# A change to a kernel

A Trainium2 kernel in raw Bass. Each change is traced through the code before it is run; then its result is given, and at the end why.

## The inputs

From the reference program:

~~~python
D_MODEL = 1024
BATCH = 1
SEQ = 512
DEPTH = 1
MIX_WIDTH = D_MODEL
ATTN_WIDTH = MIX_WIDTH // 2
SSM_WIDTH = MIX_WIDTH - ATTN_WIDTH
HEAD_DIM = 64
N_HEADS = ATTN_WIDTH // HEAD_DIM
DILATED_BRANCHES = ((128, 1), (512, 4), (2048, 16))
BLOCK = 128
SSM_GROUP = 16
N_SSM_GROUPS = SSM_WIDTH // SSM_GROUP
STATE_DIM = 64
D_FF = 2816
IN_WIDTH = 3 * ATTN_WIDTH + SSM_WIDTH
NORM_EPS = 1e-6
DT_MIN = 1e-3
DT_MAX = 1e-1
DEPTH_2 = 2
D_MIX = D_MODEL
D_POOL = D_MIX // 2
D_HGRN = D_MIX - D_POOL
POOL_WINDOWS = (2, 4, 8, 16)
N_POOL_GROUPS = len(POOL_WINDOWS)
POOL_GROUP_DIM = D_POOL // N_POOL_GROUPS
HGRN_HEADS = 4
HGRN_HEAD_DIM = D_HGRN // HGRN_HEADS
CHUNK = 64
D_IN = D_POOL + 4 * D_HGRN
D_FF_2 = ((8 * D_MODEL // 3 + 127) // 128) * 128
ALPHA = (2.0 * DEPTH_2) ** 0.25
BETA = (8.0 * DEPTH_2) ** -0.25
LN_EPS = 1e-5
RMS_EPS = 1e-6
_drawn_inputs = setup_inputs
def setup_inputs(seed=0):
    out = dict(first_inputs(seed))
    for name, value in second_inputs(seed + 1).items():
        if name != "x":
            out[name + "_2"] = value
    return out
def setup_inputs(seed=0):
    import zlib
    import numpy as np
    out = dict(_drawn_inputs(seed))
    spreads = {}
    factors = {'a_re': 64.0,
     'b_glu': 8.0,
     'ffn2_post_g': 3.235,
     'pool_scale_2': 8.0,
     'hgrn_norm_g_2': 24.543,
     'b_re': 2.845,
     'b_im': 2.882,
     'c_re': 2.846,
     'c_im': 2.725}
    for name, (base, spread) in spreads.items():
        noise = np.random.default_rng([zlib.crc32(name.encode()), seed]).standard_normal(out[name].shape)
        drawn = base * np.exp(spread * noise) if base else spread * noise
        out[name] = __import__('jax').numpy.asarray(drawn.astype(out[name].dtype))
    for name, factor in factors.items():
        out[name] = (out[name] * factor).astype(out[name].dtype)
    return out
~~~

## The kernel

This version passes the check below. Parts that the changes do not touch are left out, as marked.

~~~python
import math
import concourse.bass as bass
from concourse import mybir
P = 128
T = 512
D = 1024
KD = D // P
NF = 2816 // P
F32 = mybir.dt.float32
F32R = mybir.dt.float32r
U8 = mybir.dt.uint8
ALU = mybir.AluOpType
ACT = mybir.ActivationFunctionType
AX_X = mybir.AxisListType.X
MUL, ADD, SUB = ALU.mult, ALU.add, ALU.subtract
ALPHA = 4.0 ** 0.25
NR = 3
NH = 3
# ... lines 19 to 30 left out
def stream_plan():
# ... lines 32 to 37 left out
    def ffn_in(gate, up, base):
        for j in range(0, NF, 2):
            groups((gate, gate, up, up), (j, j + 1, base + j, base + j + 1))
# ... lines 41 to 58 left out
class Queue:
    def __init__(self, sem):
        self.sem = sem
        self.ops = []
        self.n = 0
    def __call__(self, fn, *waits, sig=True):
        self.ops.append((waits, fn, sig))
# ... lines 66 to 68 left out
        return (self.sem, self.n)
def flat(waits):
    for w in waits:
        if w is None:
            continue
        if isinstance(w, list):
            yield from flat(w)
        else:
            yield w
def run_queue(eng, queue):
    seen = {}
    for waits, fn, sig in queue.ops:
        need = {}
        for sem, value in flat(waits):
            if value > max(seen.get(id(sem), 0), need.get(id(sem), (None, 0))[1]):
                need[id(sem)] = (sem, value)
        for key, (sem, value) in need.items():
            eng.wait_ge(sem, value)
            seen[key] = value
        ins = fn(eng)
        if sig is True:
# ... lines 90 to 96 stand in the diff
    ds = [nc.alloc_semaphore(f"ds{i}") for i in range(NR)]
    dx = [nc.alloc_semaphore(f"dx{i}") for i in range(4)]
    pe, act, dve, pool = (Queue(sem[n]) for n in ("pe", "act", "dve", "pool"))
    sp = Queue(None)
    top = [1152]
    def at(name, shape, dt, offset=None):
        size = math.prod(shape[1:]) * (1 if dt == U8 else 4)
        if offset is None:
# ... lines 105 to 107 left out
    X = at("X", [P, KD, T], F32)
    Hh = at("Hh", [P, KD, T], F32R)
    Hl = at("Hl", [P, KD, T], F32R)
# ... lines 111 to 114 left out
    msk = at("msk", [P, 8, P], U8)
    ones = at("ones", [P, P], F32)
    epsc = at("epsc", [P, 4], F32)
    gh = at("gh", [P, 16], F32)
    rcol = at("rcol", [P, 48], F32)
    hcol = at("hcol", [P, 32], F32)
    small = at("small", [P, 64], F32)
    acc = at("acc", [P, T], F32)
    zsum = at("zsum", [P, T], F32)
    Rb = at("Rb", [P, T], F32)
    MUb = at("MUb", [P, T], F32)
    tmp = [at(f"tmp{i}", [P, T], F32) for i in range(5)]
    dgt = at("dgt", [P, 4, P], F32)
    sq = at("sq", [P, T], F32)
# ... lines 129 to 133 left out
    arena = top[0]
# ... lines 135 to 142 left out
    Ah, _ = ar("Ah", [P, NF, T], F32R)
    Al, _ = ar("Al", [P, NF, T], F32R)
    Y, _ = ar("Y", [P, KD, T], F32)
    cur[0] = arena
    Qf, _ = ar("Qf", [P, 4, T], F32)
    Kf, _ = ar("Kf", [P, 4, T], F32)
    Vt, _ = ar("Vt", [P, 4, T], F32)
# ... lines 150 to 154 left out
    Gre, _ = ar("Gre", [P, 16, 9, 16], F32)
    Gim, _ = ar("Gim", [P, 16, 9, 16], F32)
    Wri, o_wr = ar("Wri", [P, 2, 16, 8, 16], F32)
    W3, _ = ar("W3", [P, 32, P], F32, o_u2)
    yh, _ = ar("yh", [P, 4, T], F32R, o_u2)
    yl, _ = ar("yl", [P, 4, T], F32R, o_u2 + 8192)
    yg, _ = ar("yg", [P, 4, T], F32, o_up)
    Kr, _ = ar("Kr", [P, 32, P], F32, o_w1)
    Y2, _ = ar("Y2", [P, 8, T], F32, o_w1)
    FS, _ = ar("FS", [P, 64, 2, 16], F32, o_wr)
    XS, _ = ar("XS", [P, 64, 2, 16], F32, o_wr + 8192)
    Wt, _ = ar("Wt", [P, 16, 8, 16], F32, o_pt)
    Gt, _ = ar("Gt", [P, 16, 9, 16], F32, o_wr)
    cur[0] = arena
    QP, _ = ar("QP", [P, 4, T], F32)
    KS, _ = ar("KS", [P, 4, T], F32)
    FT, _ = ar("FT", [P, 4, T], F32)
    TT, _ = ar("TT", [P, 4 * T], F32)
    V2, _ = ar("V2", [P, 4, T], F32)
    Sc, _ = ar("Sc", [P, 4, 4, T], F32)
    Sg, _ = ar("Sg", [P, 4, T], F32)
    Oh, _ = ar("Oh", [P, 4, T], F32)
    U3, _ = ar("U3", [P, 4, 16 + T], F32)
    PA, _ = ar("PA", [P, 2, 16 + T], F32)
    Dp, Cn = zsum, MUb
    bank_t = [nc.alloc_psum_tensor(f"bank{i}", [P, T], F32) for i in range(8)]
    bfree = [[] for _ in range(8)]
    bnext = [0]
    def bank():
        while bfree[bnext[0] % 8] is None:
            bnext[0] += 1
        i = bnext[0] % 8
        bnext[0] += 1
        w = bfree[i]
        bfree[i] = None
        return i, bank_t[i], w
    def c(name, i=None, n=1):
        a, b = COLS[name]
        return cst[:, a:b] if i is None else cst[:, a + i:a + i + n]
    ident = c("ident")
    def mm(out, lhsT, rhs, start, stop, *waits, sig=False, skip=False):
        return pe(lambda e: e.matmul(out, lhsT, rhs, start=start, stop=stop, skip_group_check=skip),
                  *waits, sig=sig)
    def tr(out, in_, idn, *waits, sig=False):
        return pe(lambda e: e.transpose(out, in_, idn), *waits, sig=sig)
    def A(out, in_, func, *waits, **kw):
        return act(lambda e: e.activation(out, in_, func, **kw), *waits)
    def tt(q, out, a, b, op, *waits):
        return q(lambda e: e.tensor_tensor(out, a, b, op), *waits)
    def ts(q, out, a, s1, s2, op0, op1, *waits):
        if op1 is None:
            return q(lambda e: e.tensor_scalar(out, a, s1, None, op0), *waits)
        return q(lambda e: e.tensor_scalar(out, a, s1, s2, op0, op1), *waits)
    def stt(out, a, s, b, op0, op1, *waits, **kw):
        return dve(lambda e: e.scalar_tensor_tensor(out, a, s, b, op0, op1, **kw), *waits)
    def f32(ap):
        return ap.bitcast(F32)
# ... lines 212 to 217 left out
    def prep(u):
        if u >= n_units:
            return
        r, h = u % NR, u % NH
        hi = A(whi[:, h, :], wraw[:, r, :], ACT.Copy, (ds[r], 16 * (u // NR + 1)), unit_used.get(u - NH))
        lo_done[u] = tt(dve, wlo[:, h, :], wraw[:, r, :], f32(whi[:, h, :]), SUB, hi)
        load(u + NR)
# ... lines 225 to 232 left out
    def mm3(out, sh, sl, mh, ml, start, stop, waits, unit, sig=False):
        mm(out, sh, mh, start, False, *waits)
# ... lines 235 to 239 left out
    def gemm_group(mh, ml, hw):
        banks = [bank() for _ in range(4)]
        for k in range(KD):
            for i in range(4):
                hi, lo, w, unit = wtile()
# ... lines 245 to 248 left out
    def gemm_tokens(toks, hw):
        banks = [bank() for _ in range(4)]
        for k in range(KD):
            hi, lo, w, unit = wtile(4)
            for m in range(4):
                out = banks[m][1][:, :]
                ww = [w, hw[k], banks[m][2] if k == 0 else None]
                mm(out, toks(Hh, k, m), hi, k == 0, False, *ww)
                mm(out, toks(Hl, k, m), hi, False, False)
                last = k == KD - 1
                t = mm(out, toks(Hh, k, m), lo, False, last, sig=m == 3 and (last or unit is not None))
            if unit is not None:
                unit_used[unit] = t
        return [b[0] for b in banks], t
    def gemm_row(nk, mh, ml, mw, mid=None):
        i, b, w0 = bank()
        for k in range(nk):
            hi, lo, w, unit = wtile()
            t = mm3(b[:, :], hi, lo, mh[:, k, :], ml[:, k, :], k == 0, k == nk - 1,
                    [w, mw[k], w0 if k == 0 else None], unit, sig=k == nk - 1)
            if mid is not None:
                mid(k)
        return i, t
    for k in range(0, KD, 2):
        sp(lambda e, k=k: e.dma_start(X[:, k:k + 2, :], x_d[:, k:k + 2, :]), sig=dx[k // 2])
        if k == 0:
            sp(lambda e: e.dma_start(cst[:, :], cst_d), sig=sem["s_cst"])
    for u in range(NR):
        load(u)
    sp(lambda e: e.dma_start(tmp[4][:, :], s5_d[:, 0, :]), sig=sem["s_s5"])
    sp(lambda e: e.dma_start(MUb[:, :], s5_d[:, 1, :]), sig=sem["s_s5"])
    sp(lambda e: e.dma_start(Y[:, 0:2, :], msk_d), sig=sem["s_msk"])
    cst_in = (sem["s_cst"], 16)
    ones_in = pool(lambda e: e.memset(ones[:, :], 1.0))
# ... lines 283 to 298 stand in the diff
            lo = tt(dve, Hl[:, k, :], src, f32(Hh[:, k, :]), SUB, hi, ready, state["h_used"])
        else:
# ... lines 301 to 370 stand in the diff
        for j in range(0, NF, 2):
# ... lines 372 to 484 stand in the diff
        a_re, a_im, ldt = c("a_re"), c("a_im"), c("log_dt")
        def S(i):
            return sp5[:, i, :]
        s5_in = (sem["s_s5"], 32)
        seq = [None]
        def v(fn):
            seq[0] = dve(fn, seq[0], cst_in)
            return seq[0]
        def vtt(o, a, b, op):
            return v(lambda e: e.tensor_tensor(o, a, b, op))
        def vts(o, a, s1, s2, op0, op1=None):
            if op1 is None:
                return v(lambda e: e.tensor_scalar(o, a, s1, None, op0))
            return v(lambda e: e.tensor_scalar(o, a, s1, s2, op0, op1))
        def vstt(o, a, s, b, op0, op1):
# ... lines 500 to 511 stand in the diff
        vstt(S(5), S(4), -c1, S(2), MUL, ADD)
# ... lines 513 to 521 stand in the diff
        def PW(i, m):
            return pw[:, i, m, :]
        v(lambda e: e.memset(PW(0, 0), 1.0))
        v(lambda e: e.memset(PW(1, 0), 0.0))
        vtt(PW(0, 1), S(3), S(9), MUL)
        vtt(PW(1, 1), S(3), S(8), MUL)
        for m in range(2, 9):
            vtt(S(10), PW(0, m - 1), PW(0, 1), MUL)
            vtt(S(11), PW(1, m - 1), PW(1, 1), MUL)
            vtt(PW(0, m), S(10), S(11), SUB)
# ... lines 532 to 537 stand in the diff
            vts(PW(4, m), PW(1, 7 - m), 1.0, None, MUL)
        vts(M8[:, 0, 0:16], PW(0, 8), 1.0, None, MUL)
# ... lines 540 to 545 stand in the diff
        vtt(S(11), S(11), S(12), ADD)
        v(lambda e: e.reciprocal(S(12), S(11)))
        vtt(S(13), S(10), a_re, MUL)
        vtt(S(14), PW(1, 1), a_im, MUL)
        vtt(S(13), S(13), S(14), ADD)
        vtt(S(13), S(13), S(12), MUL)
        vtt(S(14), PW(1, 1), a_re, MUL)
# ... lines 553 to 572 stand in the diff
            return pw[:, i, 0:n, :].rearrange("p m a -> p a m").unsqueeze(3).to_broadcast([P, 16, n, 16])
        def chans(ap, n):
            return ap.unsqueeze(2).to_broadcast([P, 16, n, 16])
        seq = [af]
        def p(o, a, b, op):
            for pr in range(0, 16, 4):
                last = pool(lambda e, pr=pr: e.tensor_tensor(o[:, pr:pr + 4], a[:, pr:pr + 4], b[:, pr:pr + 4], op),
                            *seq)
            seq[0] = last
# ... lines 582 to 587 left out
        p(wre, wre, Wt[:, :, :, :], SUB)
        p(wim, rr, bi, MUL)
        p(Wt[:, :, :, :], ri, br, MUL)
        w_in = p(wim, wim, Wt[:, :, :, :], ADD)
        return w_in
    def s5_big2(w1_read):
        def powers(i, n):
            return pw[:, i, 0:n, :].rearrange("p m a -> p a m").unsqueeze(3).to_broadcast([P, 16, n, 16])
        seq = [[w1_read, state["arena"]]]
        def p(o, a, b, op):
            for pr in range(0, 16, 4):
                last = pool(lambda e, pr=pr: e.tensor_tensor(o[:, pr:pr + 4], a[:, pr:pr + 4], b[:, pr:pr + 4], op),
                            *seq)
            seq[0] = last
            return last
        cr = MUb[:, 0:256].rearrange("p (a b) -> p a b", b=16).unsqueeze(2).to_broadcast([P, 16, 9, 16])
        ci = MUb[:, 256:512].rearrange("p (a b) -> p a b", b=16).unsqueeze(2).to_broadcast([P, 16, 9, 16])
        gr, gi, gt = Gre[:, :, :, :], Gim[:, :, :, :], Gt[:, :, :, :]
        p(gr, powers(0, 9), cr, MUL)
        p(gt, powers(1, 9), ci, MUL)
        p(gr, gr, gt, SUB)
# ... lines 609 to 619 stand in the diff
            e = A(U2[:, :, m, :], b[:, :].rearrange("p (g n) -> p g n", n=16), ACT.Copy, t, rc, state["arena"],
                  scale=rcol[:, 4 + m:5 + m])
            bfree[banks[m]] = [e]
            u2.append(e)
        banks, t = gemm_group(Hh, Hl, hw)
        qk = []
        for i in range(4):
            e = stt(Qf[:, i, :], bank_t[banks[i]][:, :], 0.125, Rb[:, :], MUL, MUL, t, rb, state["arena"])
            bfree[banks[i]] = [e]
            qk.append(e)
        ups = []
        for q in range(8):
            i, b, w0 = bank()
            for s in range(4):
                t = tr(b[0:64, s * P:(s + 1) * P], U2[:, 4 * q + s, :, :], ident, u2, w0, cst_in, sig=s == 3)
            src = b[0:64, :].rearrange("p (g j s) -> p g j s", g=4, s=2)
            e1 = A(Up[0:64, 4 * q:4 * q + 4, :], src[:, :, :, 0], ACT.Copy, t, state["arena"])
            e2 = A(Up[64:128, 4 * q:4 * q + 4, :], src[:, :, :, 1], ACT.Copy, t, state["arena"])
            bfree[i] = [e2]
            ups.append(e2)
        u2_read = t
        banks, t = gemm_group(Hh, Hl, hw)
        for i in range(4):
            e = tt(dve, Kf[:, i, :], bank_t[banks[i]][:, :], Rb[:, :], MUL, t, rb, state["arena"])
            bfree[banks[i]] = [e]
            qk.append(e)
        state["Rb_used"] = e
        w1 = []
        for q in range(8):
            i, b, w0 = bank()
            for s in range(4):
                t = tr(b[:, s * P:(s + 1) * P], Wri[:, s % 2, 2 * q + s // 2, :, :], ident, w_in, w0, cst_in,
                       sig=s == 3)
            for s in range(2):
                src = b[:, s * 256:(s + 1) * 256].rearrange("p (r g q) -> p g r q", r=2, g=2)
# ... lines 655 to 663 left out
        banks, t = gemm_tokens(lambda h, k, m: h[:, k, m * P:(m + 1) * P], hw)
# ... lines 665 to 674 left out
        for q in range(4):
# ... lines 676 to 682 left out
            for g2 in range(2):
                for ri in range(2):
                    dst = FS[64 * g2:64 * g2 + 64, :, ri, 4 * q:4 * q + 4].rearrange("p j a -> p a j")
                    src = v4[64 * ri:64 * ri + 64, :, g2, :]
# ... lines 687 to 712 left out
        for m in range(8):
            sp(lambda en, m=m: en.dma_start(W3[16 * m:16 * m + 16, :, 16 * m:P], Kr[0:16, :, 0:P - 16 * m]), e, w3z,
               sig=sem["s_w3"])
        w3_in = (sem["s_w3"], 16 * 8)
        sp(lambda en: en.dma_start(Dp[:, :], att_d[:, 0, :]), state["zsum_used"], sig=sem["s_att"])
        sp(lambda en: en.dma_start(Cn[:, :], att_d[:, 1, :]), g_in, sig=sem["s_att"])
        att_in = (sem["s_att"], 32)
# ... lines 720 to 723 left out
        for j in range(63):
            xj = XS[:, j, :, :].rearrange("p a b -> p (a b)").unsqueeze(1).to_broadcast([P, 2, 32])
            a = pool(lambda e, xj=xj: e.tensor_tensor(st, xj, M, MUL), xw, fs, s5_in, sx)
            b_ = pool(lambda e, j=j: e.tensor_tensor(XS[:, j + 1, :, :], st[:, :, 0:16], FS[:, j, :, :], ADD), a)
            xw = pool(lambda e, j=j: e.tensor_tensor(XS[:, j + 1, :, :], XS[:, j + 1, :, :], st[:, :, 16:32], ADD), b_)
        state["small_used"] = xw
        def s5_out():
            y2 = []
            for q in range(8):
# ... lines 733 to 742 left out
                src = b[0:64, :].rearrange("p (s t n) -> p s t n", s=4, t=8)
# ... lines 744 to 753 left out
            for cb in range(4):
# ... lines 755 to 761 left out
                hi = A(yh[:, cb, :], yg[:, cb, :], ACT.Copy, g, mats_read)
                lo = tt(dve, yl[:, cb, :], yg[:, cb, :], f32(yh[:, cb, :]), SUB, hi, mats_read)
                yw.append([hi, lo])
            return yw
        def head(h):
# ... lines 767 to 770 left out
            for tb in range(4):
# ... lines 772 to 776 left out
                s1 = stt(s[:, 0:n], Dp[:, T - n:T], -slope, b[:, 0:n], MUL, ADD, t, att_in, state["tmp"][tb % 2])
# ... lines 778 to 795 left out
            if h % 2 == 0:
                state["ob"] = bank()
            i, b, w0 = state["ob"]
            for sb in range(4):
                t = mm(b[r, sb * P:T], Vt[:, sb, 64 * h:64 * h + 64], PT[:, sb, sb * P:T], sb == 0, sb == 3, vt, ptw, w0,
# ... lines 801 to 804 left out
            hi = A(Hh[:, hb, :], b[:, :], ACT.Copy, t, state["h_used"])
            lo = tt(dve, Hl[:, hb, :], b[:, :], f32(Hh[:, hb, :]), SUB, hi, state["h_used"])
            bfree[i] = [hi, lo]
            return [hi, lo]
        mw = []
        for h in range(HEADS):
            m = head(h)
            if m:
                mw.append(m)
            if h == 5:
                yw = s5_out()
        for nb in range(4):
            i, t = gemm_row(4, yh, yl, yw)
            s = A(tmp[nb][:, :], bank_t[i][:, :], ACT.Sigmoid, t, state["tmp"][nb], cst_in, bias=c("b_glu", nb))
            bfree[i] = [s]
            m = tt(dve, tmp[nb][:, :], tmp[nb][:, :], yg[:, nb, :], MUL, s)
            hi = A(Hh[:, 4 + nb, :], tmp[nb][:, :], ACT.Copy, m, state["h_used"])
            lo = tt(dve, Hl[:, 4 + nb, :], tmp[nb][:, :], f32(Hh[:, 4 + nb, :]), SUB, hi, state["h_used"])
            state["tmp"][nb] = lo
            mw.append([hi, lo])
        state["zsum_used"] = state["MUb_used"] = lo
        state["arena"] = [t, lo]
# ... lines 827 to 836 stand in the diff
        banks, t = gemm_group(Hh, Hl, hw)
        ft, ks = [], []
        for h in range(4):
            b = bank_t[banks[h]]
            s = A(FT[:, h, :], b[:, :], ACT.Sigmoid, t, af)
            s2 = A(KS[:, h, :], b[:, :], ACT.Sigmoid, t, af, scale=-1.0)
            bfree[banks[h]] = [s2]
            ft.append(ts(dve, FT[:, h, :], FT[:, h, :], hcol[:, 8 + 4 * l + h:9 + 4 * l + h],
                         hcol[:, 4 * l + h:4 * l + h + 1], MUL, ADD, s, lb_in))
            ks.append(ts(dve, KS[:, h, :], KS[:, h, :], hcol[:, 8 + 4 * l + h:9 + 4 * l + h], None, MUL, None, s2, lb_in))
        banks, t = gemm_group(Hh, Hl, hw)
        qp = []
        for h in range(4):
            e = A(QP[:, h, :], bank_t[banks[h]][:, :], ACT.Copy, t, af, scale=P ** -0.5)
            bfree[banks[h]] = [e]
            qp.append(e)
# ... lines 853 to 855 left out
        cur = {"q": qp, "k": ks, "t": [ft], "T": fflat, "toff": 0, "used": None, "sw": []}
        def decays(n):
            if n == 0:
                return
            if n == 1:
                cur["q"] = [tt(dve, flat4, flat4, fflat, MUL, cur["q"], ft, cur["used"])]
                return
            m = n // 2
            nb = 4 * T // n
# ... lines 865 to 875 left out
        def level(li):
            decays(LEVELS[li])
            sw = []
            for h in range(4):
# ... lines 880 to 886 left out
                src = b[:, :].rearrange("p (i t) -> p i t", i=4)
# ... lines 888 to 914 left out
        banks, t = gemm_tokens(lambda h, k, m: h[:, k, m * P:(m + 1) * P], hw)
# ... lines 916 to 922 left out
        banks, t = gemm_group(Hh, Hl, hw)
# ... lines 924 to 930 left out
        banks, t = gemm_group(Hh, Hl, hw)
        h_used = t
# ... lines 933 to 938 left out
        mw = [None] * KD
        pw_ = []
        pa = None
        for g in range(4):
            w = 2 << g
            src, sw_ = U3[:, g, :], ug[g]
            d = 1
            n = 0
            while d < w:
                dst = PA[:, n % 2, :]
                sw_ = tt(pool, dst[:, 16:16 + T], src[:, 16:16 + T], src[:, 16 - d:16 - d + T], ADD, sw_, zp, pa)
                src = dst
# ... lines 951 to 954 left out
            e1 = stt(p_[:, :], last[:, 16:16 + T], 1.0 / w, U3[:, g, 16:16 + T], MUL, SUB, sw_, state["tmp"][g])
            e2 = tt(dve, tmp[4][:, 0:16], last[:, 16:32], c("rcount", 16 * g, 16), MUL, sw_, cst_in, state["tmp"][4])
            e3 = tt(dve, p_[:, 0:16], tmp[4][:, 0:16], U3[:, g, 16:32], SUB, e2, e1)
            pa = e2
            state["tmp"][4] = e3
            hi = A(Hh[:, g, :], p_[:, :], ACT.Copy, e3, h_used)
            lo = tt(dve, Hl[:, g, :], p_[:, :], f32(Hh[:, g, :]), SUB, hi, h_used)
            state["tmp"][g] = lo
            pw_.append([hi, lo])
        level(5)
        level(6)
        for g in range(4):
            i, b, w0 = bank()
            hi, lo, w, unit = wtile()
            t = mm3(b[:, :], hi, lo, Hh[:, g, :], Hl[:, g, :], True, True, [w, pw_[g], w0], unit, sig=True)
            sc = c("pool_scale", 4 * l + g)
            hi = A(Hh[:, g, :], b[:, :], ACT.Copy, t, scale=sc)
            lo = stt(Hl[:, g, :], b[:, :], sc, f32(Hh[:, g, :]), MUL, SUB, hi)
            bfree[i] = [hi, lo]
            mw[g] = [hi, lo]
# ... lines 975 to 978 left out
        i0, b0, wb = bank()
        for h in range(4):
            i, b, w0 = bank()
            for m in range(4):
                t = mm(b[:, m * P:T], V2[:, m, h * P:(h + 1) * P], Sc[:, h, m, m * P:T], m == 0, m == 3, vt, cur["sw"],
                       cur["far"], w0, sig=m == 3)
# ... lines 985 to 991 stand in the diff
              bias=epsc[:, 0:1])
        bfree[i0] = [s]
        r = dve(lambda e: e.reciprocal(rcol[:, 0:16], small[:, 0:16]), s, state.get("rcol_used"))
# ... lines 995 to 1002 stand in the diff
            hi = A(Hh[:, 4 + h, :], tmp[h][:, :], ACT.Copy, e, h_used)
            lo = tt(dve, Hl[:, 4 + h, :], tmp[h][:, :], f32(Hh[:, 4 + h, :]), SUB, hi, h_used)
            state["tmp"][h] = lo
            mw[4 + h] = [hi, lo]
        state["arena"] = [lo, t]
# ... lines 1008 to 1050 stand in the diff
        hw = ffn_2(hw, 3 * l + 2, last=l == 1)
    assert pos[0] == n_units * 8, (pos[0], n_units)
    sp(lambda e: e.wait_ge(sem["s_out"], 16 * KD), sig=False)
    with nc.Block() as block:
        @block.sync
        def _(eng):
            run_queue(eng, sp)
# ... lines 1058 to 1086 left out
def kernel(**inputs):
# ... lines 1088 to 1112 left out
    def cols(v, n):
        return v.reshape(n, P).T
# ... lines 1115 to 1151 left out
~~~

## The check

Each version is built for the chip and then run in the instruction-level simulator with its race detector on. The run must end, and the outputs must be finite and agree with the reference within bounds. A version can fail by a data race, a semaphore race, a deadlock, NaN or inf, wrong values, a read of memory that it has not written, or a refusal by the build. The simulator fills memory that was never written with NaN and refuses most reads of bytes that still belong to an earlier tile.

## Change 1, to the kernel above

~~~diff
--- before.py
+++ after.py
@@ -90,7 +90,7 @@
             ins.then_inc(queue.sem, 1)
         elif sig:
             ins.then_inc(sig, 16)
-def build(nc, x_d, w_d, cst_d, s5_d, att_d, msk_d, out_d, taps=None):
+def build(nc, x_d, w_d, cst_d, s5_d, att_d, msk_d, out_d):
     n_units = w_d.shape[0]
     sem = {n: nc.alloc_semaphore(n) for n in ("pe", "act", "dve", "pool", "s_cst", "s_s5", "s_att", "s_msk",
                                               "s_w3", "s_out")}
@@ -283,16 +283,11 @@
     pool(lambda e: e.memset(epsc[:, 0:1], 1e-6))
     pool(lambda e: e.memset(epsc[:, 1:2], 1e-5))
     eps_in = pool(lambda e: e.memset(epsc[:, 2:3], math.pi / 2))
-    pd = {"act": [cst_in, eps_in], "dve": [cst_in]}
     gh_in = ts(dve, gh[:, 0:8], c("g_f1post"), 0.5, None, MUL, None, cst_in)
     gh_in = ts(dve, gh[:, 8:16], c("g_f2post"), 0.5, None, MUL, None, cst_in)
-    prep(0)
-    prep(1)
-    msk_in = dve(lambda e: e.tensor_copy(msk[:, :, :].rearrange("p a b -> p (a b)"),
-                                         Y[:, 0:2, :].rearrange("p a b -> p (a b)")), (sem["s_msk"], 16))
     state = {"x": [(dx[k // 2], 16) for k in range(KD)], "h_used": None, "acc_used": None, "zsum_used": None,
-             "tmp": [None] * 5, "dg_used": None, "Rb_used": None, "MUb_used": None, "arena": None,
-             "sq_used": None, "y_free": msk_in}
+             "tmp": [None] * 5, "dg_used": None, "dg_n": 0, "Rb_used": None, "MUb_used": None, "arena": None,
+             "sq_used": None, "y_free": None}
     def split_h(k, src, scale, ready):
         if scale is None:
             hi = A(Hh[:, k, :], src, ACT.Copy, ready, state["h_used"])
@@ -301,70 +296,86 @@
             hi = A(Hh[:, k, :], src, ACT.Copy, ready, state["h_used"], cst_in, scale=scale)
             lo = stt(Hl[:, k, :], src, scale, f32(Hh[:, k, :]), MUL, SUB, hi, ready, state["h_used"], cst_in)
         return [hi, lo]
-    def add_square(src, first, ready):
-        if first:
-            t = tt(pool, acc[:, :], src, src, MUL, ready, state["acc_used"])
+    def square(src, k, ready):
+        if k == KD - 1:
+            state["sq"] = A(sq[:, :], src, ACT.Square, ready, state["sq_used"])
+        elif k == 0:
+            state["acc"] = A(acc[:, :], src, ACT.Square, ready, state["acc_used"])
         else:
-            s = tt(pool, sq[:, :], src, src, MUL, ready, state["sq_used"], state.get("acc"))
-            t = tt(pool, acc[:, :], acc[:, :], sq[:, :], ADD, s)
-        state["acc"] = t
-        return t
-    def col_sums(src, b, col, ready, w0, perm=False):
-        for m in range(4):
-            lhsT = src[:, m::4] if perm else src[:, m * P:(m + 1) * P]
-            t = mm(b[:, col + 2 * m:col + 2 * m + 2], lhsT, ones[:, 0:2], True, True, ready, w0, ones_in,
-                   sig=m == 3, skip=True)
+            i, b, w0 = bank()
+            s = A(b[:, :], src, ACT.Square, ready, w0)
+            state["acc"] = tt(dve, acc[:, :], b[:, :], acc[:, :], ADD, s, state["acc"])
+            bfree[i] = [state["acc"]]
+    def col_sums(srcs, b, col, w0, perm=False):
+        for j, (src, ready) in enumerate(srcs):
+            for m in range(4):
+                lhsT = src[:, m::4] if perm else src[:, m * P:(m + 1) * P]
+                t = mm(b[:, col + 2 * m:col + 2 * m + 2], lhsT, ones[:, 0:2], j == 0, j == len(srcs) - 1, ready, w0,
+                       ones_in, sig=m == 3, skip=True)
         return t
     def spread(cols, ready, b, w0):
+        n = state["dg_n"]
+        state["dg_n"] += 1
+        diag = tmp[4][:, :] if n % 2 else dgt[:, :, :].rearrange("p a b -> p (a b)")
+        used = state["tmp"][4] if n % 2 else state["dg_used"]
         for m in range(4):
-            dg = ts(dve, dgt[:, m, :], ident, cols(m), None, MUL, None, ready, state["dg_used"], cst_in)
+            dg = ts(dve, diag[:, m * P:(m + 1) * P], ident, cols(m), None, MUL, None, ready, used, cst_in)
         for m in range(4):
-            t = mm(b[:, m * P:(m + 1) * P], ones[:, :], dgt[:, m, :], True, True, dg, w0, sig=m == 3, skip=True)
-        state["dg_used"] = t
-        return t
-    def rms_cols(ready, perm):
+            t = mm(b[:, m * P:(m + 1) * P], ones[:, :], diag[:, m * P:(m + 1) * P], True, True, dg, w0, sig=m == 3,
+                   skip=True)
+        if n % 2:
+            state["tmp"][4] = t
+        else:
+            state["dg_used"] = t
+        return t, dg
+    def sqrt_table():
+        A(epsc[:, 3:4], epsc[:, 0:1], ACT.Sqrt, eps_in)
+    def rms_cols(perm):
         i, b, w0 = bank()
-        t = col_sums(acc[:, :], b, 0, ready, w0)
+        srcs = [(acc[:, :], state["acc"]), (sq[:, :], state["sq"])]
+        t = col_sums(srcs, b, 0, w0)
         if perm:
-            t = col_sums(acc[:, :], b, 8, ready, None, perm=True)
-        state["acc_used"] = t
+            t = col_sums(srcs, b, 8, None, perm=True)
+        state["acc_used"] = state["sq_used"] = t
         n = 8 if perm else 4
-        s = A(small[:, 0:n], b[:, 0:2 * n:2], ACT.Sqrt, t, eps_in, state.get("small_used"), state.get("rcol_used"),
-              scale=1.0 / D, bias=epsc[:, 0:1])
-        bfree[i] = [s]
-        r = dve(lambda e: e.reciprocal(rcol[:, 0:n], small[:, 0:n]), s, state.get("rcol_used"))
+        v = A(small[:, 0:n], b[:, 0:2 * n:2], ACT.Sqrt, t, eps_in, state.get("small_used"), scale=1.0 / D,
+              bias=epsc[:, 0:1])
+        r = dve(lambda e: e.reciprocal(rcol[:, 0:n], small[:, 0:n]), v, state.get("rcol_used"))
+        bfree[i] = [v]
         state["small_used"] = r
         return r
-    def pre_norm(g, perm=False):
-        hw = []
-        for k in range(KD):
-            hw.append(split_h(k, X[:, k, :], c(g, k), state["x"][k]))
-            sqd = add_square(X[:, k, :], k == 0, state["x"][k])
-        state["x_read"] = [hw, sqd]
-        return hw, sqd
-    def rms_spread(sqd, perm=False):
-        r = rms_cols(sqd, perm)
+    def rms_spread(perm=False):
+        r = rms_cols(perm)
         i, b, w0 = bank()
-        t = spread(lambda m: rcol[:, m:m + 1], r, b, w0)
-        state["rcol_used"] = state["dg_used"]
+        t, dg = spread(lambda m: rcol[:, m:m + 1], r, b, w0)
+        state["rcol_used"] = dg
         cp = A(Rb[:, :], b[:, :], ACT.Copy, t, state["Rb_used"])
         bfree[i] = [cp]
         return r, cp
-    def post_norm(g, ycp):
-        sqd = None
-        r = rms_cols(state["acc"], False)
+    def pre_norm(g, k, ready):
+        h = split_h(k, X[:, k, :], c(g, k), ready)
+        square(X[:, k, :], k, ready)
+        return h
+    def post_norm(g, ycp, then):
+        r = rms_cols(False)
         i, b, w0 = bank()
-        t = spread(lambda m: rcol[:, m:m + 1], r, b, w0)
-        state["rcol_used"] = state["dg_used"]
-        xs = []
+        t, dg = spread(lambda m: rcol[:, m:m + 1], r, b, w0)
+        state["rcol_used"] = dg
+        bb = [bank(), bank()]
+        used = [bb[0][2], bb[1][2]]
+        hw = []
         for k in range(KD):
-            a = tt(dve, tmp[k % 2][:, :], Y[:, k, :], b[:, :], MUL, t, ycp[k], state["tmp"][k % 2])
-            xs.append(stt(X[:, k, :], tmp[k % 2][:, :], g(k), X[:, k, :], MUL, ADD, a, gh_in, cst_in,
-                          state.get("x_read")))
-            state["tmp"][k % 2] = xs[-1]
+            bk = bb[k % 2][1]
+            a = tt(dve, bk[:, :], Y[:, k, :], b[:, :], MUL, t, ycp[k], used[k % 2])
+            x = stt(X[:, k, :], bk[:, :], g(k), X[:, k, :], MUL, ADD, a, gh_in, cst_in, state["x"][k])
+            used[k % 2] = x
+            state["x"][k] = x
+            hw.append(then(k, x))
         bfree[i] = [a]
-        state["x"] = xs
+        for j in range(2):
+            bfree[bb[j][0]] = [used[j]]
         state["y_free"] = a
+        return hw
     def ffn_in(hw, rsp):
         aw = []
         rs = None
@@ -372,113 +383,131 @@
             banks, t = gemm_group(Hh, Hl, hw)
             if rsp is not None and rs is None:
                 rs = rsp()
+            g = [bank_t[banks[i]] for i in range(2)]
+            u = [bank_t[banks[2 + i]] for i in range(2)]
+            s, v = tmp[0:2], tmp[2:4]
+            tu = state["tmp"]
+            if rs is not None:
+                m1 = [tt(dve, s[i][:, :], g[i][:, :], Rb[:, :], MUL, t, rs, tu[i]) for i in range(2)]
+                s1 = [A(s[i][:, :], s[i][:, :], ACT.Silu, m1[i]) for i in range(2)]
+                s2 = [tt(pool, s[i][:, :], s[i][:, :], Rb[:, :], MUL, s1[i]) for i in range(2)]
+                gfree = m1
+                state["Rb_used"] = [m1, s2]
+            else:
+                s2 = [A(s[i][:, :], g[i][:, :], ACT.Silu, t, tu[i]) for i in range(2)]
+                gfree = s2
+            m2 = [tt(dve, v[i][:, :], u[i][:, :], s[i][:, :], MUL, t, s2[i], tu[2 + i]) for i in range(2)]
+            hi = [A(Ah[:, j + i, :], v[i][:, :], ACT.Copy, m2[i], state["arena"]) for i in range(2)]
+            lo = [tt(dve, Al[:, j + i, :], v[i][:, :], f32(Ah[:, j + i, :]), SUB, hi[i], state["arena"])
+                  for i in range(2)]
             for i in range(2):
-                g, u = bank_t[banks[i]], bank_t[banks[2 + i]]
-                s = tmp[2 * i]
-                v = tmp[2 * i + 1]
-                jj = j + i
-                if rs is not None:
-                    m1 = tt(dve, s[:, :], g[:, :], Rb[:, :], MUL, t, rs, state["tmp"][2 * i])
-                    s1 = A(s[:, :], s[:, :], ACT.Silu, m1)
-                    s2 = tt(pool, s[:, :], s[:, :], Rb[:, :], MUL, s1)
-                    gfree = m1
-                else:
-                    s2 = A(s[:, :], g[:, :], ACT.Silu, t, state["tmp"][2 * i])
-                    gfree = s2
-                m2 = tt(dve, v[:, :], u[:, :], s[:, :], MUL, t, s2, state["tmp"][2 * i + 1])
-                hi = A(Ah[:, jj, :], v[:, :], ACT.Copy, m2, state["arena"])
-                lo = tt(dve, Al[:, jj, :], v[:, :], f32(Ah[:, jj, :]), SUB, hi, state["arena"])
-                state["tmp"][2 * i] = m2
-                state["tmp"][2 * i + 1] = lo
-                bfree[banks[i]] = [gfree]
-                bfree[banks[2 + i]] = [m2]
-                aw.append([hi, lo])
+                tu[i] = m2[i]
+                tu[2 + i] = lo[i]
+                bfree[banks[i]] = [gfree[i]]
+                bfree[banks[2 + i]] = [m2[i]]
+                aw.append([hi[i], lo[i]])
+            next(side, None)
         state["h_used"] = t
-        if rs is not None:
-            state["Rb_used"] = [m1, s2]
         return aw
     def out_rms(nk, mh, ml, mw):
         ycp = []
         for nb in range(KD):
             i, t = gemm_row(nk, mh, ml, mw)
+            if nb == KD - 1:
+                sqrt_table()
+                square(bank_t[i][:, :], nb, t)
             cp = A(Y[:, nb, :], bank_t[i][:, :], ACT.Copy, t, state.get("y_free"), state["arena"])
             bfree[i] = [cp]
             ycp.append(cp)
-            add_square(Y[:, nb, :], nb == 0, cp)
+            if nb < KD - 1:
+                square(Y[:, nb, :], nb, cp)
         return ycp, t
     def out_ln(nk, mh, ml, mw, half, li, last=False):
-        zs = []
-        zt = None
+        zc = []
         sh = {}
-        bmu = None
+        def centre():
+            i, b, w0 = bank()
+            t = col_sums([(zsum[:, :], sh["z1"])], b, 0, w0)
+            cm = ts(dve, rcol[:, 16:20], b[:, 0:8:2], 1.0 / 256, None, MUL, None, t, state.get("mcol_used"))
+            ch = ts(dve, rcol[:, 20:24], b[:, 0:8:2], 1.0 / 512, None, MUL, None, t, state.get("mcol_used"))
+            bfree[i] = [ch]
+            sh["mcol"] = cm
+            sh["half"] = ch
+            sh["zt"] = [sh["zt"], t]
+        def centre_2():
+            i, b, w0 = bank()
+            t, dg = spread(lambda m: rcol[:, 16 + m:17 + m], sh["mcol"], b, w0)
+            mu = A(MUb[:, :], b[:, :], ACT.Copy, t, state["MUb_used"])
+            bfree[i] = [mu]
+            for k in range(4, KD):
+                state["x"][k] = tt(pool, X[:, k, :], X[:, k, :], MUb[:, :], SUB, mu, state["x"][k])
+            sh["mu"] = mu
+        def mid(k, nb):
+            if nb == 2 and k == nk // 2:
+                centre()
+            if nb == 3 and k == 1:
+                centre_2()
         for nb in range(KD):
-            if nb == 6:
-                pass
-            def mid(k, nb=nb):
-                if nb == 6 and k == nk - 1:
-                    i, b, w0 = bank()
-                    t = col_sums(zsum[:, :], b, 0, sh["z5"], w0)
-                    cm = A(rcol[:, 16:20], b[:, 0:8:2], ACT.Copy, t, state.get("mcol_used"), scale=1.0 / 768)
-                    bfree[i] = [cm]
-                    sh["mcol"] = cm
-                if nb == 7 and k == 3:
-                    i, b, w0 = bank()
-                    t = spread(lambda m: rcol[:, 16 + m:17 + m], sh["mcol"], b, w0)
-                    cp = A(MUb[:, :], b[:, :], ACT.Copy, t, state["MUb_used"])
-                    bfree[i] = [cp]
-                    sh["mu"] = cp
-            i, t = gemm_row(nk, mh, ml, mw, mid)
+            i, t = gemm_row(nk, mh, ml, mw, lambda k, nb=nb: mid(k, nb))
+            if nb == KD - 1:
+                sqrt_table()
             z = stt(Y[:, nb, :], bank_t[i][:, :], half, X[:, nb, :], MUL, ADD, t, state["x"][nb],
                     state.get("y_free"), state["arena"])
             bfree[i] = [z]
             if nb == 1:
-                zt = tt(pool, zsum[:, :], Y[:, 0, :], Y[:, 1, :], ADD, zs[0], z, state["zsum_used"])
-            elif nb > 1:
-                zt = tt(pool, zsum[:, :], zsum[:, :], Y[:, nb, :], ADD, zt, z, sh.get("mcol"))
-            if nb == 5:
-                sh["z5"] = zt
-            zs.append(z)
-            if nb == 6:
-                z6 = zt
+                sh["zt"] = sh["z1"] = tt(pool, zsum[:, :], Y[:, 0, :], Y[:, 1, :], ADD, zc[0], z, state["zsum_used"])
+            elif 1 < nb < 7:
+                sh["zt"] = tt(pool, zsum[:, :], zsum[:, :], Y[:, nb, :], ADD, sh["zt"], z)
+            zc.append(z)
+            if nb == 3:
+                for k in range(4):
+                    zc[k] = tt(dve, Y[:, k, :], Y[:, k, :], MUb[:, :], SUB, zc[k], sh["mu"], sh["zt"])
+                    square(Y[:, k, :], k, zc[k])
+                state["MUb_used"] = [state["x"][7], zc[3]]
+            elif nb > 3:
+                square(Y[:, nb, :], nb, z)
         gemm_end = t
-        zc = []
+        i, b, w0 = bank()
+        t1 = col_sums([(zsum[:, :], sh["zt"]), (Y[:, 7, :], zc[7])], b, 0, w0)
+        i_, b_, w_ = bank()
+        t2 = col_sums([(acc[:, :], state["acc"]), (sq[:, :], state["sq"])], b_, 0, w_)
+        state["zsum_used"] = state["acc_used"] = state["sq_used"] = t2
+        su = state.get("small_used")
+        d1 = stt(small[:, 0:4], b[:, 0:8:2], 1.0 / D, rcol[:, 20:24], MUL, SUB, t1, sh["half"], su)
+        d2 = tt(dve, small[:, 4:8], small[:, 0:4], small[:, 0:4], MUL, d1)
+        i1, b1, w1 = bank()
+        td, dg = spread(lambda m: small[:, m:m + 1], d1, b1, w1)
+        d3 = stt(small[:, 8:12], b_[:, 0:8:2], 1.0 / D, small[:, 4:8], MUL, SUB, t2, d2)
+        bfree[i] = [d1]
+        bfree[i_] = [d3]
+        sd = A(small[:, 12:16], small[:, 8:12], ACT.Sqrt, d3, eps_in, bias=epsc[:, 1:2])
+        r = dve(lambda e: e.reciprocal(rcol[:, 0:4], small[:, 12:16]), sd, state.get("rcol_used"))
+        i2, b2, w2 = bank()
+        tr_, dg = spread(lambda m: rcol[:, m:m + 1], r, b2, w2)
+        state["rcol_used"] = state["mcol_used"] = state["small_used"] = dg
+        xs, hw = [], []
+        bx = [bank(), bank()]
+        used = [bx[0][2], bx[1][2]]
         for k in range(KD):
-            zc.append(tt(dve, Y[:, k, :], Y[:, k, :], MUb[:, :], SUB, zs[k], sh["mu"], zt))
-            add_square(Y[:, k, :], k == 0, zc[k])
-        state["MUb_used"] = zc[-1]
-        i, b, w0 = bank()
-        t = col_sums(zsum[:, :], b, 0, zt, w0)
-        t = col_sums(acc[:, :], b, 8, state["acc"], None)
-        state["zsum_used"] = state["acc_used"] = t
-        m = A(small[:, 0:8], b[:, 0:16:2], ACT.Copy, t, state.get("small_used"), scale=1.0 / D)
-        bfree[i] = [m]
-        d1 = tt(dve, small[:, 8:12], small[:, 0:4], rcol[:, 16:20], SUB, m, sh["mcol"])
-        d2 = tt(dve, small[:, 12:16], small[:, 8:12], small[:, 8:12], MUL, d1)
-        d3 = tt(dve, small[:, 16:20], small[:, 4:8], small[:, 12:16], SUB, d2)
-        s = A(small[:, 20:24], small[:, 16:20], ACT.Sqrt, d3, eps_in, bias=epsc[:, 1:2])
-        r = dve(lambda e: e.reciprocal(rcol[:, 0:4], small[:, 20:24]), s, state.get("rcol_used"))
-        mr = tt(dve, rcol[:, 20:24], rcol[:, 0:4], small[:, 8:12], MUL, r)
-        state["small_used"] = mr
-        i1, b1, w1 = bank()
-        t1 = spread(lambda m: rcol[:, m:m + 1], r, b1, w1)
-        i2, b2, w2 = bank()
-        t2 = spread(lambda m: rcol[:, 20 + m:21 + m], mr, b2, w2)
-        state["rcol_used"] = state["mcol_used"] = state["dg_used"]
-        xs, hw = [], []
-        for k in range(KD):
-            a = tt(dve, Y[:, k, :], Y[:, k, :], b1[:, :], MUL, t1, zc[k], state["acc"])
-            bb = tt(dve, Y[:, k, :], Y[:, k, :], b2[:, :], SUB, t2, a)
-            x = A(X[:, k, :], Y[:, k, :], ACT.Identity, bb, zs[k], cst_in, scale=c("ln_g", li * 8 + k),
-                  bias=c("ln_b", li * 8 + k))
+            lg, lb_ = c("ln_g", li * 8 + k), c("ln_b", li * 8 + k)
+            a = tt(dve, Y[:, k, :], Y[:, k, :], b1[:, :], SUB, td, zc[k], state["sq"], state["acc"], t1)
+            n = tt(dve, Y[:, k, :], Y[:, k, :], b2[:, :], MUL, tr_, a)
             if last:
+                x = A(X[:, k, :], Y[:, k, :], ACT.Identity, n, zc, cst_in, scale=lg, bias=lb_)
                 sp(lambda e, k=k: e.dma_start(out_d[:, k, :], X[:, k, :]), x, sig=sem["s_out"])
                 continue
-            h = split_h(k, X[:, k, :], None, x)
-            hw.append(h)
-            xs.append(ts(pool, X[:, k, :], X[:, k, :], ALPHA, None, MUL, None, h, x))
+            bk = bx[k % 2][1]
+            x = A(bk[:, :], Y[:, k, :], ACT.Identity, n, cst_in, used[k % 2], scale=lg, bias=lb_)
+            hi = A(Hh[:, k, :], bk[:, :], ACT.Copy, x, state["h_used"])
+            xs.append(A(X[:, k, :], bk[:, :], ACT.Copy, x, zc, scale=ALPHA))
+            lo = tt(dve, Hl[:, k, :], bk[:, :], f32(Hh[:, k, :]), SUB, xs[k], state["h_used"])
+            used[k % 2] = lo
+            hw.append([hi, lo])
         bfree[i1] = [a]
-        bfree[i2] = [bb]
-        state["y_free"] = x
+        bfree[i2] = [n]
+        for j in range(2):
+            bfree[bx[j][0]] = [used[j]]
+        state["y_free"] = [x, xs]
         state["x"] = xs
         return hw, gemm_end
     def s5_small():
@@ -500,12 +529,14 @@
             return v(lambda e: e.scalar_tensor_tensor(o, a, s, b, op0, op1))
         t = A(S(0), ldt, ACT.Exp, cst_in)
         seq[0] = t
+        yield
         vtt(S(1), S(0), a_re, MUL)
         t = vtt(S(2), S(0), a_im, MUL)
         mag = A(S(3), S(1), ACT.Exp, t)
         magic = 1.5 * 2.0 ** 23
         vts(S(4), S(2), 1.0 / (2 * math.pi), magic, MUL, ADD)
         vts(S(4), S(4), magic, None, SUB)
+        yield
         c1 = 6.28125
         c2 = 0.00193500518798828125
         c3 = 2 * math.pi - c1 - c2
@@ -513,9 +544,11 @@
         vstt(S(5), S(4), -c2, S(5), MUL, ADD)
         vstt(S(5), S(4), -c3, S(5), MUL, ADD)
         t = vts(S(5), S(5), math.pi, -math.pi, ALU.min, ALU.max)
+        yield
         sn = A(S(6), S(5), ACT.Sin, t, scale=0.5)
         cs = A(S(7), S(5), ACT.Sin, t, eps_in, scale=-0.5, bias=epsc[:, 2:3])
         seq[0] = [sn, cs, mag]
+        yield
         vstt(S(8), S(6), 2.0, S(7), MUL, MUL)
         vstt(S(9), S(6), -2.0, S(6), MUL, MUL)
         vts(S(9), S(9), 1.0, None, ADD)
@@ -532,6 +565,8 @@
             vtt(S(10), PW(0, m - 1), PW(1, 1), MUL)
             vtt(S(11), PW(1, m - 1), PW(0, 1), MUL)
             vtt(PW(1, m), S(10), S(11), ADD)
+            if m % 3 == 2:
+                yield
         vts(pw[:, 2, :, :], pw[:, 1, :, :], -1.0, None, MUL)
         for m in range(8):
             vts(PW(3, m), PW(0, 7 - m), 1.0, None, MUL)
@@ -540,6 +575,7 @@
         vts(M8[:, 0, 16:32], PW(2, 8), 1.0, None, MUL)
         vts(M8[:, 1, 0:16], PW(1, 8), 1.0, None, MUL)
         vts(M8[:, 1, 16:32], PW(0, 8), 1.0, None, MUL)
+        yield
         vts(S(10), PW(0, 1), -1.0, None, ADD)
         vtt(S(11), a_re, a_re, MUL)
         vtt(S(12), a_im, a_im, MUL)
@@ -553,20 +589,22 @@
         vtt(S(15), S(10), a_im, MUL)
         vtt(S(14), S(14), S(15), SUB)
         vtt(S(14), S(14), S(12), MUL)
+        yield
         wr = S(13).unsqueeze(2).to_broadcast([P, 16, 16])
         wi = S(14).unsqueeze(2).to_broadcast([P, 16, 16])
         bre = tmp[4][:, 0:256].rearrange("p (a b) -> p a b", b=16)
         bim = tmp[4][:, 256:512].rearrange("p (a b) -> p a b", b=16)
         t3 = dgt[:, 0:2, :].rearrange("p a b -> p (a b)").rearrange("p (a b) -> p a b", b=16)
-        seq[0] = [seq[0], s5_in]
+        seq[0] = [seq[0], s5_in, state["dg_used"]]
         vtt(Bre[:, :, :], wr, bre, MUL)
         vtt(t3, wi, bim, MUL)
         vtt(Bre[:, :, :], Bre[:, :, :], t3, SUB)
         vtt(Bim[:, :, :], wr, bim, MUL)
         vtt(t3, wi, bre, MUL)
         t = vtt(Bim[:, :, :], Bim[:, :, :], t3, ADD)
-        state["tmp"][4] = state["dg_used"] = t
-        return t
+        state["tmp"][4] = t
+        state["dg_used"] = [state["dg_used"], t]
+        state["s5_in"] = t
     def s5_big(small_in):
         af = [state["arena"], small_in]
         def powers(i, n):
@@ -609,11 +647,11 @@
         p(gi, powers(2, 9), cr, MUL)
         p(gt, powers(0, 9), ci, MUL)
         return p(gi, gi, gt, SUB)
-    def mixer_1(s5_in):
-        hw, sqd = pre_norm("g_mpre", perm=True)
+    def mixer_1(hw):
+        s5_in = state["s5_in"]
         w_in = s5_big(s5_in)
         banks, t = gemm_tokens(lambda h, k, m: h[:, k, m::4], hw)
-        rc, rb = rms_spread(sqd, perm=True)
+        rc, rb = rms_spread(perm=True)
         u2 = []
         for m in range(4):
             b = bank_t[banks[m]]
@@ -827,10 +865,10 @@
         state["y_free"] = None
         ycp, t = out_rms(KD, Hh, Hl, mw)
         state["h_used"] = t
-        post_norm(lambda k: c("g_mpost", k), ycp)
+        return post_norm(lambda k: c("g_mpost", k), ycp, lambda k, x: pre_norm("g_f2pre", k, x))
     def mixer_2(l, hw):
         af = state["arena"]
-        lbc = hcol[:, 0:8]
+        lb_in, msk_in = state["lb_in"], state["msk_in"]
         zs = pool(lambda e: e.memset(Sc[:, :, :, :], 0.0), af)
         zp = pool(lambda e: e.memset(U3[:, :, 0:16], 0.0), af)
         zp = pool(lambda e: e.memset(PA[:, :, 0:16], 0.0), af)
@@ -985,7 +1023,7 @@
             e = A(Oh[:, h, :], b[:, :], ACT.Copy, t, af)
             s = A(tmp[h][:, :], b[:, :], ACT.Square, t, state["tmp"][h])
             bfree[i] = [s]
-            t = col_sums(tmp[h][:, :], b0, 8 * h, s, wb)
+            t = col_sums([(tmp[h][:, :], s)], b0, 8 * h, wb)
             state["tmp"][h] = t
             oh.append(e)
         s = A(small[:, 0:16], b0[:, 0:32:2], ACT.Sqrt, t, eps_in, state.get("small_used"), scale=1.0 / P,
@@ -995,8 +1033,8 @@
         state["small_used"] = r
         for h in range(4):
             i, b, w0 = bank()
-            t = spread(lambda m: rcol[:, 4 * h + m:4 * h + m + 1], r, b, w0)
-            state["rcol_used"] = t
+            t, dg = spread(lambda m: rcol[:, 4 * h + m:4 * h + m + 1], r, b, w0)
+            state["rcol_used"] = dg
             e = tt(dve, Oh[:, h, :], Oh[:, h, :], b[:, :], MUL, t, oh[h])
             bfree[i] = [e]
             e = stt(tmp[h][:, :], Oh[:, h, :], c("hg", l), Sg[:, h, :], MUL, MUL, e, sg[h], state["tmp"][h], cst_in)
@@ -1008,43 +1046,58 @@
         state["y_free"] = None
         hw, t = out_ln(KD, Hh, Hl, mw, 1.0, 3 * l + 1)
         return hw
-    def ffn_1(pre, post_g):
-        hw, sqd = pre_norm(pre)
-        aw = ffn_in(hw, lambda: rms_spread(sqd)[1])
+    def ffn_1(hw, post_g, then):
+        aw = ffn_in(hw, lambda: rms_spread()[1])
         state["arena"] = None
         ycp, t = out_rms(NF, Ah, Al, aw)
-        state["arena"] = t
-        post_norm(post_g, ycp)
-        state["arena"] = [t, state["x"][-1]]
+        hw = post_norm(post_g, ycp, then)
+        state["arena"] = [t, state["y_free"]]
+        return hw
     def ffn_2(hw, li, last=False):
         aw = ffn_in(hw, None)
         state["arena"] = None
         hw, t = out_ln(NF, Ah, Al, aw, 0.5, li, last)
         state["arena"] = [t, state["y_free"]]
         return hw
-    s5_in = s5_small()
-    lb = c("lb")
-    d = tt(dve, hcol[:, 16:20], lb[:, 0:4], lb[:, 4:8], ALU.max, cst_in)
-    d = tt(dve, hcol[:, 20:24], lb[:, 0:4], hcol[:, 16:20], SUB, d)
-    d = tt(dve, hcol[:, 24:28], lb[:, 4:8], hcol[:, 16:20], SUB, d)
-    e = A(hcol[:, 20:28], hcol[:, 20:28], ACT.Exp, d)
-    d = tt(dve, hcol[:, 16:20], hcol[:, 20:24], hcol[:, 24:28], ADD, e)
-    d = dve(lambda e: e.reciprocal(hcol[:, 28:32], hcol[:, 16:20]), d)
-    d = tt(dve, hcol[:, 20:24], hcol[:, 20:24], hcol[:, 28:32], MUL, d)
-    d = tt(dve, hcol[:, 24:28], hcol[:, 24:28], hcol[:, 28:32], MUL, d)
-    d = tt(dve, hcol[:, 24:28], hcol[:, 20:24], hcol[:, 24:28], ADD, d)
-    d = tt(dve, hcol[:, 0:4], hcol[:, 20:24], hcol[:, 20:24], SUB, d)
-    d = tt(dve, hcol[:, 4:8], hcol[:, 24:28], hcol[:, 20:24], SUB, d)
-    lb_in = ts(dve, hcol[:, 8:16], hcol[:, 0:8], -1.0, 1.0, MUL, ADD, d)
-    ffn_1("g_f1pre", lambda k: gh[:, k:k + 1])
-    mixer_1(s5_in)
-    ffn_1("g_f2pre", lambda k: gh[:, 8 + k:9 + k])
+    def bounds():
+        lb = c("lb")
+        d = tt(dve, hcol[:, 16:20], lb[:, 0:4], lb[:, 4:8], ALU.max, cst_in)
+        d = tt(dve, hcol[:, 20:24], lb[:, 0:4], hcol[:, 16:20], SUB, d)
+        d = tt(dve, hcol[:, 24:28], lb[:, 4:8], hcol[:, 16:20], SUB, d)
+        e = A(hcol[:, 20:28], hcol[:, 20:28], ACT.Exp, d)
+        yield
+        d = tt(dve, hcol[:, 16:20], hcol[:, 20:24], hcol[:, 24:28], ADD, e)
+        d = dve(lambda e: e.reciprocal(hcol[:, 28:32], hcol[:, 16:20]), d)
+        d = tt(dve, hcol[:, 20:24], hcol[:, 20:24], hcol[:, 28:32], MUL, d)
+        d = tt(dve, hcol[:, 24:28], hcol[:, 24:28], hcol[:, 28:32], MUL, d)
+        d = tt(dve, hcol[:, 24:28], hcol[:, 20:24], hcol[:, 24:28], ADD, d)
+        d = tt(dve, hcol[:, 0:4], hcol[:, 20:24], hcol[:, 20:24], SUB, d)
+        d = tt(dve, hcol[:, 4:8], hcol[:, 24:28], hcol[:, 20:24], SUB, d)
+        state["lb_in"] = ts(dve, hcol[:, 8:16], hcol[:, 0:8], -1.0, 1.0, MUL, ADD, d)
+    def beside():
+        state["msk_in"] = dve(lambda e: e.tensor_copy(msk[:, :, :].rearrange("p a b -> p (a b)"),
+                                                      Y[:, 0:2, :].rearrange("p a b -> p (a b)")), (sem["s_msk"], 16))
+        state["y_free"] = state["msk_in"]
+        yield
+        yield from s5_small()
+        yield
+        yield from bounds()
+    side = beside()
+    prep(0)
     hw = []
-    xs = []
     for k in range(KD):
-        hw.append(split_h(k, X[:, k, :], None, state["x"][k]))
-        xs.append(ts(pool, X[:, k, :], X[:, k, :], ALPHA, None, MUL, None, hw[k]))
-    state["x"] = xs
+        hw.append(pre_norm("g_f1pre", k, state["x"][k]))
+        if k == 1:
+            prep(1)
+    hw = ffn_1(hw, lambda k: gh[:, k:k + 1], lambda k, x: pre_norm("g_mpre", k, x))
+    hw = mixer_1(hw)
+    def no_norm(k, x):
+        h = split_h(k, X[:, k, :], None, x)
+        state["x"][k] = A(X[:, k, :], X[:, k, :], ACT.Copy, h, scale=ALPHA)
+        return h
+    hw = ffn_1(hw, lambda k: gh[:, 8 + k:9 + k], no_norm)
+    for _ in side:
+        pass
     for l in range(2):
         hw = ffn_2(hw, 3 * l)
         hw = mixer_2(l, hw)
~~~

### Trace

1. Hunks in order.
 - `taps` is dropped. The start-up loses `pd`, the early `prep` calls and the early `msk` copy; `state` gains `dg_n`.
 - `add_square` becomes `square` (ACT Square into `acc`, `sq` or a bank, then a DVE add). `col_sums` takes a list of sources.
 - `spread` alternates `dgt` and `tmp[4]` and also returns `dg`. `rms_cols` sums `acc` and `sq`.
 - `post_norm` works through two extra banks and calls `then(k, x)`.
 - `ffn_in` is regrouped and steps `side`. `out_rms` calls `square` and `sqrt_table`.
 - `out_ln` is rewritten: `zsum`, `MUb`, `rcol[16:24]`, `small[0:16]`, six late banks.
 - `s5_small` and `bounds` become generators. `mixer_1`, `mixer_2` and the driver take `hw`, `lb_in`, `msk_in` and `s5_in` from arguments or `state`.

2. Generator count: is `state["s5_in"]` set before `mixer_1` reads it? `ffn_in` runs `range(0, 22, 2)`, so 11 calls of `next(side, None)`. Call 1 ends at the yield after the mask copy. Calls 2 to 5 end at the four yields through Sin. Calls 6, 7 and 8 end at m = 2, 5, 8. Call 9 ends after `M8`, call 10 after S(14). Call 11 runs the tail, sets `state["s5_in"]` and stops at the yield in `beside`. So the name exists exactly in time. `bounds` is entered on the first trip of the second `ffn_1`, and `for _ in side` finishes what is left before `mixer_2` reads `lb_in` and `msk_in`. `y_free` is set by call 1, before `out_rms` writes `Y`.

3. Does the new use of `tmp[4]` as a diagonal overwrite the S5 input loaded there by DMA? `spread` number 0 is in the first trip of `ffn_1` and uses `dgt`. Number 1 is in `post_norm`, after call 11 has read `bre` and `bim`, and it waits on `state["tmp"][4] = t`. The tail of `s5_small` writes `dgt` after `seq[0] = [seq[0], s5_in, state["dg_used"]]`, so it follows the matmuls of spread 0. Both directions are ordered.

4. `square`: k = 0 writes `acc` after `acc_used`; k = 1 to 6 each take a bank, ACT writes it after `w0`, and DVE adds it after `s, state["acc"]`; k = 7 writes `sq` after `sq_used`. The DVE add has one PSUM input, which is legal. The bank is freed on the add. No gap here.

5. Can `bank()` find no free bank and spin? In `ffn_in` four are held while `rsp` takes one, frees it, then takes one more: 5. `post_norm` holds 3 and `square` borrows one: 4. The tail of `out_ln` peaks at `b1`, `b2` and two `bx`: 4. The loop always finds one.

6. `post_norm` drops `state["x_read"]`. Can X[:, k] be rewritten under an earlier reader? The readers are `split_h` and `square`. Gemms wait on both halves of `hw`, and `col_sums` waits on `acc` and `sq`; the PE queue then runs the output gemm, whose results feed `t`. The write of X waits on `t` through `a`. Per bank, `a` waits `used[k % 2]`, the DVE result of two trips before. Ordered.

7. Now `col_sums`, with its loops run by hand. The code is `for j, (src, ready) in enumerate(srcs)` outside, `for m in range(4)` inside, with flags `j == 0, j == len(srcs) - 1`. For `rms_cols`, `col = 0`, source 0 is `acc`, source 1 is `sq`, and all outputs are two-column slices of one bank on 128 partitions.
 - j = 0, m = 0: start, columns 0-1 receive the `acc` sum.
 - j = 0, m = 1: start, columns 2-3. m = 2: start, columns 4-5. m = 3: start, columns 6-7.
 - j = 1, m = 0 to 3: no start, meant to add `sq` to columns 0-1, 2-3, 4-5, 6-7.

8. Does a start on columns 2-3 leave the group on columns 0-1 open for accumulation? The Trainium skill, on PSUM, states that the first-matmul flag clears the written bits over the whole 2 KiB bank on the quadrants written, whichever columns the matmul itself covers, and that a matmul without the flag overwrites where the bit is clear. It describes this exact case: two open groups in one bank and quadrant cannot both use the flag, and the result is a lost partial sum with no error. All 128 partitions are written, so all four quadrants are cleared at each start.

9. Bits after j = 0: only columns 6-7 are set, since the m = 3 start wiped 0-5. Then j = 1: columns 0-1, 2-3 and 4-5 are overwritten with the `sq` sum alone; columns 6-7 add. So 384 of the 512 tokens lose the seven-eighths of the square sum held in `acc`, and 128 tokens are right. `skip=True` turns off the group check on these matmuls, so that check does not stop it. The earlier form had `True, True` for every slice, one source per slice, and never accumulated; this fault comes in with the list form.

10. With `perm`, the second call starts at columns 8-15 in the same bank. Its starts clear bits but not the data of the finished columns 0-7; within 8-15 the same loss occurs for its first three slices. `mixer_2` passes one source, so its sums are unharmed.

11. Size in the values: `rms_cols` takes Sqrt of about 128/1024 of the mean square instead of 1024/1024. The reciprocal in `rcol` is about sqrt(8) = 2.8 times too large for three quarters of the tokens. It goes into `Rb` and scales the gate before Silu, and into `post_norm`, where it scales the branch added to X.

12. `out_ln` has two such pairs: `zsum` with `Y[:, 7, :]`, and `acc` with `sq`. For m = 0 to 2, `d3` becomes the square sum of block 7 over 1024, less `d1` squared. The block term is near an eighth of the variance and `d1` is a small mean offset, so `d3` should stay positive for ordinary data; the output comes out wrong by about 2.8 times rather than NaN.

13. Other `out_ln` orderings. `centre` reads `zsum` at nb = 2, and the next pool write waits `sh["zt"] = [sh["zt"], t]`. `centre_2` subtracts `MUb` from X blocks 4-7 and replaces `state["x"][k]`, which `z` awaits. Blocks 0-3 are centred after `sh["zt"]`. In the tail, `a` overwrites Y after `zc[k]`, `sq`, `acc` and `t1`. `lo` waits `xs[k]`, the last ACT reader of the bank, and the next use waits `lo`. These close.

14. `ffn_in` writes `tmp[0:4]` after `tu`, and `lo` and `m2` are carried on per slot. `sqrt_table` writes only `epsc[:, 3:4]`, which no printed line reads. The left-out lines between the hunks are not needed for the finding.

15. Weighing: no unordered access, wait cycle or early read turned up in the printed lines. The certain fault on every schedule is the interleaved starts in `col_sums`, first met in `rms_spread` of the first `ffn_1` and repeated in every norm that passes two sources. The forecast is a run that ends with finite outputs far from the reference. What remains open is a NaN from a negative `d3`, which is less likely, or a builder that treats `start` more narrowly than the whole bank.

Verdict before the run: it gives wrong values (chance of passing: 10 in 100).

### Result

The version deadlocked.

~~~text
DeadlockException: Deadlock detected!
simulate(): machine quiescent with 64 timeline(s) still parked — deadlock:
  core 0 I-16122: parked on SemWait { wait: SyncWait { sync_type: semaphore, id: 103, ant_name: Some("pool"), wait_mode: sem_ge_imm, wait_value: Some(332), wait_reg: None }, receive_overhead_ns: 8 }
  core 0 I-19437: parked on SemWait { wait: SyncWait { sync_type: semaphore, id: 101, ant_name: Some("act"), wait_mode: sem_ge_imm, wait_value: Some(663), wait_reg: None }, receive_overhead_ns: 7 }
[cut]
~~~

## Trying a fix

The message, cut after two entries, shows waits for `pool` 332 and `act` 663. `run_queue` flattens wait lists only after all queues are built. `out_ln` stores one list in both `state["y_free"] = [x, xs]` and `state["x"] = xs`; `ffn_2` puts `y_free` in `arena`. The next `out_ln` makes `centre_2` replace entries 4 to 7 of that list with later pool results. The `Sc` memset waiting on `af` then waits for its own queue's future, likely the 332; after `mixer_2`, `z` would wait for a subtraction that needs `z`. The change's element assignment in `centre_2` set this off. A repair can freeze the list: copying it at the one hand-over covers every holder. Separately, steps 7 to 9 found the interleaved starts in `col_sums`; each column pair must finish before the next start.

~~~diff
--- before.py
+++ after.py
@@ -308,6 +308,6 @@
             bfree[i] = [state["acc"]]
     def col_sums(srcs, b, col, w0, perm=False):
-        for j, (src, ready) in enumerate(srcs):
-            for m in range(4):
+        for m in range(4):
+            for j, (src, ready) in enumerate(srcs):
                 lhsT = src[:, m::4] if perm else src[:, m * P:(m + 1) * P]
                 t = mm(b[:, col + 2 * m:col + 2 * m + 2], lhsT, ones[:, 0:2], j == 0, j == len(srcs) - 1, ready, w0,
@@ -509,5 +509,5 @@
             bfree[bx[j][0]] = [used[j]]
         state["y_free"] = [x, xs]
-        state["x"] = xs
+        state["x"] = list(xs)
         return hw, gemm_end
     def s5_small():
~~~

With its own copy, `state["x"]` can be rewritten while `y_free` and `arena` keep the old ACT results, so every wait names an operation queued earlier. With `m` outside, each pair of columns receives both sources before the next start clears the bank's bits; finished data stay. The last matmul still signals, and banks and memory are unchanged. The remaining risk is a race or an error in the new statistics that the deadlock hid, perhaps in left-out lines. Chance of passing: 84 in 100.

The patched version passed the check.

The run confirms that the two hunks together pass; neither was tested alone, and the patched version was not run on a chip. The copy cures the circular wait: `y_free` keeps the ACT results and adds no order. The `m` loop outside cures the lost sums. All of the change is kept; only the first matmuls for later column slices now follow the second source of earlier ones. No other place to mend shows in the printed lines.

## Why change 1 failed

What decides the deadlock is when a wait is read. `Queue.__call__` stores `(waits, fn, sig)` as given, so a (semaphore, count) pair is fixed at once, while a list means whatever it holds when `run_queue` walks it. Before the change `y_free` held a single `x`, and `out_ln` put a new list in `state["x"]` instead of editing entries of the old one.

By the code, the emitted waits cannot be met, so a chip would hang too (not run); the Trainium skill on hangs names unsatisfiable semaphore waits as a usual cause.

The second fault rests on the PSUM rule that steps 8 and 9 apply: a start clears the written bits of the whole bank in the quadrants written, and a later matmul without start overwrites where the bit is clear. Before the change each slice was one matmul with `True, True`, so no partial sum had to survive another slice's start.

The trace in hindsight. Step 13 went wrong. It noted that `centre_2` "replaces `state["x"][k]`, which `z` awaits", and closed, assuming that a wait holds the value current when the instruction is queued. That is true of `state["x"][nb]`, which passes a (semaphore, count) pair, but not of a list passed whole. No step set `state["y_free"] = [x, xs]` beside `state["x"] = xs`, nor followed it through `state["arena"] = [t, state["y_free"]]` into `af`. Step 15's statement that no wait cycle turned up is therefore false, and so is its forecast of a run that ends.

The `col_sums` fault of steps 7 to 9 stands by the skill's PSUM rule, and the patched version does not have it. Its effect on the outputs was not seen: the deadlock left no finished run to compare, and the try mended both faults at once.

To carry over. Where waits are stored and flattened only after tracing, check whether later code edits in place any list put into a wait, under the same name or another, above all when a change turns a reassigned list into one updated by index.
